# A change to a kernel

A Trainium2 kernel in raw Bass. Each change is traced through the code before it is run; then its result is given, and at the end why.

## The inputs

From the reference program:

~~~python
D_MODEL = 2048
BATCH = 1
SEQ = 256
DEPTH = 1
MEM_LEN = 256
HEAD_DIM = 64
RWKV_WIDTH = D_MODEL // 2
RWKV_HEADS = RWKV_WIDTH // HEAD_DIM
DECAY_LORA = max(32, int(round(1.8 * RWKV_WIDTH ** 0.5 / 32)) * 32)
AAA_LORA = max(32, int(round(1.8 * RWKV_WIDTH ** 0.5 / 32)) * 32)
GATE_LORA = max(32, int(round(0.6 * RWKV_WIDTH ** 0.8 / 32)) * 32)
GN_EPS = 64e-5
SWA_WIDTH = D_MODEL - RWKV_WIDTH
SWA_Q_HEADS = SWA_WIDTH // HEAD_DIM
SWA_KV_HEADS = max(1, SWA_Q_HEADS // 8)
SWA_GROUP = SWA_Q_HEADS // SWA_KV_HEADS
WINDOW = 128
BLOCK = 128
ROPE_THETA = 10000.0
SHIFT_COLS = 3 * RWKV_WIDTH + DECAY_LORA + AAA_LORA + GATE_LORA
SWA_COLS = SWA_WIDTH + 2 * SWA_KV_HEADS * HEAD_DIM
IN_COLS = SHIFT_COLS + SWA_COLS
XATTN_HEADS = 4
XATTN_HEAD_DIM = D_MODEL // XATTN_HEADS
D_FF = ((8 * D_MODEL // 3 + 255) // 256) * 256
RMS_EPS = 1e-6
NEG_INF = -1e30
kernel_name = 'hymba_rwkv7_swa_sink_macaron_layer'
~~~

The reference program's inputs, by name, type and shape:

~~~text
x: float32 [1, 256, 2048]
mem: float32 [1, 256, 2048]
f1_norm: float32 [1, 2048]
f1_gate: float32 [1, 2048, 5632]
f1_up: float32 [1, 2048, 5632]
f1_down: float32 [1, 5632, 2048]
mix_norm: float32 [1, 2048]
w_in: float32 [1, 2048, 4640]
b_in_attn: float32 [1, 1280]
rw_mu: float32 [1, 3360]
rw_w0: float32 [1, 1024]
rw_decay_up: float32 [1, 64, 1024]
rw_a0: float32 [1, 1024]
rw_aaa_up: float32 [1, 64, 1024]
rw_gate_up: float32 [1, 160, 1024]
rw_k_k: float32 [1, 1024]
rw_k_a: float32 [1, 1024]
rw_r_k: float32 [1, 16, 64]
rw_lnx_w: float32 [1, 1024]
rw_lnx_b: float32 [1, 1024]
attn_sinks: float32 [1, 16]
w_out: float32 [1, 2048, 2048]
b_out: float32 [1, 2048]
xa_norm: float32 [1, 2048]
mem_norm: float32 [1, 2048]
w_xq: float32 [1, 2048, 2048]
w_xkv: float32 [1, 2048, 4096]
w_xo: float32 [1, 2048, 2048]
f2_norm: float32 [1, 2048]
f2_gate: float32 [1, 2048, 5632]
f2_up: float32 [1, 2048, 5632]
f2_down: float32 [1, 5632, 2048]
final_norm: float32 [2048]
~~~

## The kernel

This version passes the check below. Parts that the changes do not touch are left out, as marked.

~~~python
from contextlib import ExitStack
import numpy as np
import concourse.bass as bass
from concourse import mybir
F32 = mybir.dt.float32
F32R = mybir.dt.float32r
ALU = mybir.AluOpType
ACT = mybir.ActivationFunctionType
AX_X = mybir.AxisListType.X
P = 128
D = 2048
T = 256
KT = D // P
# ... lines 14 to 18 left out
C = 1024
UN = C // P
# ... lines 21 to 25 left out
L = 64
# ... lines 27 to 29 left out
COLS = 2 * P
# ... lines 31 to 34 left out
STEPS = D_FF // COLS
# ... lines 36 to 105 left out
    def before(self, b, i=0, nb=0):
# ... lines 107 to 121 left out
def build(nc, A, out):
    W, B = Weights(), Blocks()
    full = [True] * 4
    V_UP1, B_UP1 = W.add(full, 2 * STEPS), B.add([0, 1], STEPS)
# ... lines 126 to 136 left out
    V_DOWN2, B_DOWN2 = W.add([True] * 11 + [False], 8), B.add([1, 0], 4)
    X1, MIX, MEM, XA, F2, FINAL = range(6)
    FILL_X, FILL_MIX, FILL_MEM, FILL_XA, FILL_F2 = range(5)
    ctx = ExitStack()
    with ctx:
# ... lines 142 to 144 left out
        def S(name):
            if name not in sems:
                sems[name] = ctx.enter_context(nc.semaphore(name))
            return sems[name]
        def need(eng, i, *names):
            for n in names:
                eng.wait_ge(S(n), i + 1)
# ... lines 152 to 160 left out
        sq = sb("sq", [P, 2, T])
        sqacc = sb("sqacc", [P, T])
        ones = sb("ones", [P, P])
        ident = sb("unit", [P, P])
        ms = sb("ms", [P, T])
        rstd = sb("rstd", [P, T])
        small = sb("small", [P, 152])
# ... lines 168 to 171 left out
        M = sb("M", [P, M_WORDS])
# ... lines 173 to 231 left out
        Yi = xview(1024, UN, P)
        gup = M[:, X0[0]:X0[0] + 2 * C].rearrange("p (a b) -> p a b", b=C)
# ... lines 234 to 238 left out
        Sc = view(512, UN, L)
# ... lines 240 to 244 left out
        KX = view(KT * T, KT, T)
        VX = view(2 * D, 2, D)
# ... lines 247 to 253 left out
        mid = ctx.enter_context(nc.psum_tensor("mid", [P, 4, 512], F32))
        bank = [mid[:, n, :] for n in range(4)]
        b8 = [bk.rearrange("p (u t) -> p u t", t=L) for bk in bank]
        b4 = [bk.rearrange("p (u t) -> p u t", t=P) for bk in bank]
        b2 = [bk.rearrange("p (u t) -> p u t", t=T) for bk in bank]
        two = [mid[:, 2 * n:2 * n + 2, :].rearrange("p b (u t) -> p (b u) t", t=P) for n in range(2)]
        dram_x = nc.dram_tensor("spill_x", (D, T), F32, kind="Internal").ap().rearrange("(t p) n -> p t n", p=P)
        dram_k = nc.dram_tensor("spill_k", (D, T), F32, kind="Internal").ap().rearrange("(t p) n -> p t n", p=P)
        dram_v = nc.dram_tensor("spill_v", (T, D), F32, kind="Internal").ap().rearrange("(t p) n -> p t n", p=P)
# ... lines 263 to 275 left out
        def pc(name, k=0):
            a = PCOL[name] + k
            return par[:, bass.ds(a, 1)] if not isinstance(a, int) else par[:, a:a + 1]
        def plain(eng):
            eng.sem_inc(S("passed"), 1)
        def per_unit(name):
            return par[:, PCOL[name]:PCOL[name] + UN].unsqueeze(2).to_broadcast([P, UN, L])
# ... lines 283 to 290 left out
        def load(sp, v, src, i=0, per=0):
            s, n = v % RING, W.uses(v, i, per)
            if W.count(v) > 1:
                sp.wait_ge(low_ready[s], n - 1)
                if not isinstance(i, int):
                    plain(sp)
            sp.dma_start(raw[:, s, :].rearrange("p (t n) -> p t n", n=src.shape[2]), src).then_inc(raw_landed[s], 16)
        def split_high(act, v, i=0, per=0):
            if W.missing(v):
                return
            s, n = v % RING, W.uses(v, i, per)
            act.wait_ge(raw_landed[s], 16 * n)
            if W.count(v) > 1:
                act.wait_ge(parts_used[s], n - 1)
            act.activation(parts[:, s, :, 0, :], raw[:, s, :].rearrange("p (t n) -> p t n", n=COLS), ACT.Copy)\
               .then_inc(high_ready[s], 1)
        def split_low(dve, v, i=0, per=0):
# ... lines 308 to 311 left out
            dve.tensor_tensor(parts[:, s, :, 1, :], raw[:, s, :].rearrange("p (t n) -> p t n", n=COLS),
                              parts[:, s, :, 0, :].bitcast(F32), ALU.subtract).then_inc(low_ready[s], 1)
        def ahead(split, eng, v, chunks, i=0, per=0):
            for j in range(chunks):
                split(eng, v + j + LEAD, i, per)
# ... lines 317 to 345 left out
        def copy_low(act, b, v_last, i=0, per=0):
            p = B.pair[b]
            act.wait_ge(parts_used[v_last % RING], W.uses(v_last, i, per))
            act.activation(low[:, p, :, :], acc[p][:, :, 1, :], ACT.Copy).then_inc(low_copied, 1)
        def add_low(dve, b, i=0, nb=0):
            p = B.pair[b]
            dve.wait_ge(low_copied, b + 1 + i * nb)
            dve.tensor_tensor(total[:, :, :], acc[p][:, :, 0, :], low[:, p, :, :], ALU.add).then_inc(bank_free[p], 1)
            dve.wait_ge(bank_free[p], 2 + B.before(b, i, nb))
        rb = rstd[:, :].unsqueeze(1).to_broadcast([P, 2, T])
        def fill_act(act, norm, gain, blk, src, fill):
            for e in range(2):
# ... lines 358 to 364 stand in the diff
            plain(act)
            act.activation(sq[:, :, :], src[:, bass.ds(2 * blk, 2), :], ACT.Square).then_inc(S("sq_ready"), 1)
        def fill_dve(dve, gain, blk, src, fill):
            dve.wait_ge(S("xs_high"), 8 * fill + blk + 1)
            for e in range(2):
                k = 2 * blk + e
                m = dve.scalar_tensor_tensor(xs[:, bass.ds(k, 1), 1, :], src[:, bass.ds(k, 1), :], pc(gain, k),
                                             xs[:, bass.ds(k, 1), 0, :].bitcast(F32), ALU.mult, ALU.subtract)
            m.then_inc(S("xs_ready"), 1)
        def filled(fill):
# ... lines 375 to 392 stand in the diff
                for e in range(2):
                    pe.matmul(to[:, 256 + e:257 + e], sqacc[:, e * P:(e + 1) * P], ones[:, 0:1],
                              start=True, stop=True)
            pe.matmul(to[:, 0:T], ones[:, :], sqacc[:, :], start=True, stop=True).then_inc(S("ms_ready"), 1)
        def norm_act(act, norm):
            act.wait_ge(S("ms_eps"), norm + 1)
            if norm == MEM:
                act.activation(small[:, 146:148], small[:, 144:146], ACT.Sqrt)
            act.activation(ms[:, :], ms[:, :], ACT.Sqrt).then_inc(S("root_ready"), 1)
        def norm_dve(dve, norm):
            dve.wait_ge(S("ms_ready"), norm + 1)
            to = bank[2 if norm == MEM else 0]
            if norm == MEM:
                dve.tensor_scalar(small[:, 144:146], to[:, 256:258], RMS_EPS, None, ALU.add)
            dve.tensor_scalar(ms[:, :], to[:, 0:T], RMS_EPS, None, ALU.add).then_inc(S("ms_eps"), 1)
            dve.wait_ge(S("root_ready"), norm + 1)
            if norm == MEM:
                dve.reciprocal(rcol[:, :], small[:, 146:148])
            dve.reciprocal(rstd[:, :], ms[:, :]).then_inc(S("dve_step"), 1)
# ... lines 412 to 415 left out
        def ffn_act(act, ffn, b0, v0, vend):
# ... lines 417 to 421 left out
            def up_part(b, v, step, i=0):
# ... lines 423 to 425 left out
                plain(act)
                act.activation(hs[:, bass.ds(step * 2, 2), 0, :], total[:, :, :], ACT.Copy)\
                   .then_inc(S("hidden_high"), 1)
            gate_part(b0, v0)
            with act.Fori(0, STEPS - 1) as i:
                ahead(split_high, act, v0 + 4, 4, i, 8)
                up_part(b0 + 1, v0 + 4, i, i)
                ahead(split_high, act, v0 + 8, 4, i, 8)
                gate_part(b0 + 2, v0 + 8, i)
            ahead(split_high, act, vend - 4, 4)
            up_part(b0 + 2 * STEPS - 1, vend - 4, STEPS - 1)
        def ffn_dve(dve, ffn, b0, v0, vend):
# ... lines 438 to 440 left out
            def up_part(b, step, i=0):
# ... lines 442 to 451 left out
                dve.tensor_tensor(hs[:, bass.ds(step * 2, 2), 1, :], total[:, :, :],
                                  hs[:, bass.ds(step * 2, 2), 0, :].bitcast(F32), ALU.subtract)\
                   .then_inc(S("hidden_split"), 1)
            gate_part(b0)
            with dve.Fori(0, STEPS - 1) as i:
                own.rounds(i, 2)
                ahead(split_low, dve, v0 + 4, 4, i, 8)
                up_part(b0 + 1, i, i)
                ahead(split_low, dve, v0 + 8, 4, i, 8)
                gate_part(b0 + 2, i)
            own.end(STEPS - 1)
            ahead(split_low, dve, vend - 4, 4)
            up_part(b0 + 2 * STEPS - 1, STEPS - 1)
        def ffn_pe(pe, ffn, b0, v0, vend, norm, fill):
            products(pe, b0, v0, 4, xs, filled(fill))
            norm_pe(pe, norm)
            with pe.Fori(0, STEPS - 1) as i:
# ... lines 469 to 475 left out
        def resid_act(act, res, b, v_last, blk, norm, gain, fill, i=0, per=0):
            copy_low(act, b, v_last, i, per)
            act.wait_ge(S("x_updated"), 8 * res + blk + 1)
            plain(act)
            if fill is None:
# ... lines 481 to 486 stand in the diff
            add_low(dve, b, i, nb)
            xx = x[:, bass.ds(2 * blk, 2), :]
            if bias:
                for e in range(2):
                    xe = x[:, bass.ds(2 * blk + e, 1), :]
                    m = dve.scalar_tensor_tensor(xe, total[:, e:e + 1, :], pc(bias, 2 * blk + e), xe, ALU.add, ALU.add)
# ... lines 493 to 495 left out
            dve.wait_ge(S("x_updated"), 8 * res + blk + 1)
            if fill is not None:
                fill_dve(dve, gain, blk, x, fill)
        @block.sync
        def _(sp):
            def cols(name):
                return A[name].rearrange("(t p) n -> p t n", p=P)
            def piece(w, j, c0):
                return w[:, KC * j:KC * (j + 1), c0:c0 + COLS] if isinstance(c0, int) else \
                    w[:, KC * j:KC * (j + 1), bass.ds(c0, COLS)]
            def ffn(v_up, v_down, pre):
                wg, wu, wd = cols(pre + "_gate"), cols(pre + "_up"), cols(pre + "_down")
                for j in range(8):
                    load(sp, v_up + j, piece((wg, wu)[j // 4], j % 4, 0))
                with sp.Fori(0, STEPS - 1) as i:
                    for j in range(8):
                        load(sp, v_up + 8 + j, piece((wg, wu)[j // 4], j % 4, i * COLS + COLS), i, 8)
                with sp.Fori(0, 8) as i:
                    for j in range(11):
                        load(sp, v_down + j, piece(wd, j, i * COLS), i, 12)
            def square(v, name, c0=0, order=(0, 1, 2, 3)):
                w = cols(name)
                with sp.Fori(0, 8) as i:
                    for j in range(4):
                        load(sp, v + j, piece(w, order[j], i * COLS + c0), i, 4)
            ffn(V_UP1, V_DOWN1, "f1")
            win = cols("w_in")
            for b in range(4):
                for j in range(4):
# ... lines 525 to 531 stand in the diff
                load(sp, V_LORA + j, piece(win, j, LORA_COL))
            for j in range(2):
                load(sp, V_TAIL + j, win[:, 8 * j:8 * j + 8, TAIL_COL:TAIL_COL + P])
            with sp.Fori(0, 12) as i:
                for j in range(4):
                    load(sp, V_RKV + j, piece(win, j, i * COLS), i, 4)
            wkv = cols("w_xkv")
            for j in range(4):
                load(sp, V_MEM + j, piece(wkv, j, 0))
            with sp.Fori(0, TC - 1) as c:
                for m in range(1, 5):
                    for j in range(4):
                        load(sp, V_MEM + 4 * m + j, piece(wkv, j, mem_block(m, c)[1] * COLS), c, 16)
            for m in range(1, 4):
                for j in range(4):
                    load(sp, V_MEM + 4 * m + j, piece(wkv, j, mem_block(m, TC - 1)[1] * COLS), TC - 1, 16)
            square(V_OUT, "w_out", 0, (2, 3, 0, 1))
# ... lines 549 to 556 stand in the diff
        def _(pool):
            pool.memset(small[:, 140:141], 0.0).then_inc(bank_free[0], 1)
            pool.memset(small[:, 141:142], 0.0).then_inc(bank_free[1], 1)
            pool.memset(small[:, 142:143], 0.0).then_inc(S("sq_added"), 1)
            pool.memset(ones[:, :], 1.0 / D).then_inc(S("ones_ready"), 1)
            sum_squares(pool, X1)
            sum_squares(pool, MIX)
# ... lines 564 to 572 stand in the diff
            pool.dma_start(daw[0:64, :], A["rw_decay_up"]).then_inc(S("rw_tables"), 16)
            pool.dma_start(daw[64:128, :], A["rw_aaa_up"]).then_inc(S("rw_tables"), 16)
            pool.wait_ge(S("swa_done"), 4)
            pool.dma_start(dram_q, q_all).then_inc(S("y_spilled"), 16)
            for m in (Bh, Kh, Abd, AakT, Pm):
                pool.memset(m, 0.0).then_inc(S("rw_cleared"), 1)
            for p in range(2):
# ... lines 580 to 590 stand in the diff
                    .then_inc(S("X_pairs"), 1)
                need(pool, c, "X_pairs")
                pool.tensor_tensor(Xi, Xi, ident[:, :].unsqueeze(1).to_broadcast([P, UN, P]), ALU.add)
                for n in range(5):
                    if n:
                        pool.wait_ge(S("P_done"), c * 5 + n)
                    a = rwc["level"][0] + n * P
                    pool.tensor_tensor(Am, Araw, rwt[:, a:a + P].unsqueeze(1).to_broadcast([P, UN, P]), ALU.mult)\
                        .then_inc(S("Am"), 1)
            with pool.Fori(0, TC - 1) as c:
                masks(c)
# ... lines 602 to 608 stand in the diff
            pool.dma_start(x[:, 0:8, :], dram_x[:, 0:8, :]).then_inc(S("x_back"), 16)
            need(pool, 3, "gate_done")
            pool.dma_start(x[:, 8:16, :], dram_x[:, 8:16, :]).then_inc(S("x_back"), 16)
# ... lines 612 to 622 stand in the diff
            if kind == "pe":
                chunk_products(eng, b, v - j % 4, j % 4, 4, xs, None, i, 8, 2)
            elif kind == "act":
                split_high(eng, v + LEAD, i, 8)
                if j % 4 == 3:
                    copy_low(eng, b, v, i, 8)
            else:
                split_low(eng, v + LEAD, i, 8)
                if j % 4 == 3:
                    add_low(eng, b, i, 2)
                    shift_in(eng)
                    for e in range(2):
                        k = i * 4 + 2 * n + e
                        m = eng.scalar_tensor_tensor(rkv[:, bass.ds(k, 1), :], up[:, e:e + 1, :], pc("mu", k),
# ... lines 637 to 644 left out
        def mem_chunk(eng, kind, c, m, j, tiles=range(KC)):
# ... lines 646 to 650 left out
            elif kind == "act":
                split_high(eng, v + j + LEAD, c, 16)
                if j == 3:
                    copy_low(eng, b, v + 3, c, 16)
            else:
                split_low(eng, v + j + LEAD, c, 16)
                if j == 3:
                    add_low(eng, b, c, 4)
                    eng.wait_ge(kv_spilled[odd_one], c * 32 + 16 * (m // 2 + 1))
                    by = rcol[:, :].unsqueeze(2).to_broadcast([P, 2, T]) if by_token else rb
                    eng.tensor_tensor((gate, up)[odd_one][:, :, :], total[:, :, :], by, ALU.mult)\
                       .then_inc(S("kv_out"), 1)
        def mem_store(act, c, m):
            by_token, col = mem_block(m, c)
            act.wait_ge(S("kv_out"), c * 4 + m + 1)
            if by_token:
                dst = dram_v[:, :, bass.ds((col - 8) * COLS, COLS)]
            else:
                dst = dram_k[:, bass.ds(col * 2, 2), :]
            act.dma_start(dst, (gate, up)[m % 2][:, :, :]).then_inc(kv_spilled[m % 2], 16)
        XSCALE = float(D // 4) ** -0.5
        xmax, xneg, xsum, xrec = (small[:, 112 + 4 * n:116 + 4 * n] for n in range(4))
        mx, negm, es, sums, rden = (small[:, 72 + 8 * n:80 + 8 * n] for n in range(5))
        def halves(eng, dst, src, name, mask=None, scale=None):
            for h in range(2):
                rows, co = slice(h * HD, h * HD + HD), slice(h * L, h * L + L)
                if mask is not None:
                    m = eng.tensor_tensor(dst[rows, :, co], src[rows, :, :],
                                          mask[rows, :].unsqueeze(1).to_broadcast([HD, UN, L]), ALU.mult)
                elif scale is not None:
                    m = eng.tensor_tensor(dst[rows, :, co], src[rows, :, :], scale[rows, :, :], ALU.mult)
                elif eng is nc.scalar:
                    m = eng.activation(dst[rows, :, co], src[rows, :, :], ACT.Copy)
                else:
                    m = eng.tensor_copy(dst[rows, :, co], src[rows, :, :])
            if name:
                m.then_inc(S(name), 1)
        def bcast(table):
            return table.unsqueeze(1).to_broadcast([P, UN, L])
        def odd(m, b, e):
            return m.rearrange("p (n two b) -> p n two b", two=2, b=b)[:, :, e, :]
# ... lines 692 to 708 stand in the diff
                for u in range(2):
                    ahead(split_high, act, V_DOWN1 + 12 * u, 12, i, 24)
                    resid_act(act, 0, B_DOWN1 + u, V_DOWN1 + 12 * u + 10, 2 * i + u, MIX, "mix_norm", FILL_MIX, i, 24)
            ahead(split_high, act, V_Q, 4)
            norm_act(act, MIX)
            copy_low(act, B_Q, V_Q + 3)
            for b in range(1, 4):
                ahead(split_high, act, V_Q + 4 * b, 4)
                copy_low(act, B_Q + b, V_Q + 4 * b + 3)
            ahead(split_high, act, V_KV, 4)
            copy_low(act, B_KV, V_KV + 3)
            ahead(split_high, act, V_LORA, 4)
            copy_low(act, B_LORA, V_LORA + 3)
            need(act, 0, "v_turned", "vpad_cleared")
            for g in range(2):
                vp = vpad[:, g, :].rearrange("p (b e n) -> p b e n", b=2, e=2)
                for e in range(2):
                    m = act.activation(vp[:, :, e, e * HD:(e + 1) * HD],
                                       bank[1].rearrange("p (b n) -> p b n", n=P)[:, 0:2, g * HD:(g + 1) * HD],
                                       ACT.Copy)
            m.then_inc(S("vpad_ready"), 1)
            need(act, 0, "k_selected")
            act.activation(kpad, mid[:, 2:4, :].rearrange("p b (u t) -> p (b u) t", t=T), ACT.Copy)\
               .then_inc(S("kpad_ready"), 1)
            ahead(split_high, act, V_TAIL, 4)
            copy_low(act, B_TAIL, V_TAIL + 1)
# ... lines 735 to 741 stand in the diff
                square(act, MEM, i * 2, x)
                rkv_chunk(act, "act", i, 2)
                need(act, i, "sinks_less_max")
                act.activation(es, es, ACT.Exp).then_inc(S("sink_exp"), 1)
                for h in range(4):
                    act.activation(sc[:, h, 0:128], sc[:, h, 0:128], ACT.Exp, bias=negm[:, h:h + 1],
# ... lines 748 to 753 left out
                square(act, MEM, i * 2 + 1, x)
                need(act, i, "probs_turned")
                act.activation(pt, mid[:, 0:3, :].rearrange("p b (u t) -> p (b u) t", t=P), ACT.Copy)\
# ... lines 757 to 759 left out
            def prepare(n, step):
                if step == 0:
                    ts = bass.ds(n * L, L)
                    if not isinstance(n, int):
                        plain(act)
                    act.activation(tzc, lora[:, 0, ts], ACT.Copy).then_inc(S("tz_copied"), 1)
                    need(act, n, "kk_raw")
                    act.activation(t2, kk, ACT.Square).then_inc(S("kk_sq"), 1)
                if step == 1:
# ... lines 769 to 773 left out
                    act.activation(t2, b8[0], ACT.Sqrt).then_inc(S("kk_norm"), 1)
                if step == 2:
                    need(act, n, "cum_ready")
                    act.activation(Wx[:, :, 1:65], cum, ACT.Exp, scale=-DECAY)
                    act.activation(Winv, cum, ACT.Exp, scale=DECAY).then_inc(S("W_ready"), 1)
            def turn(n, *parts):
                for part in parts:
                    dst, src = ((Araw, two[0]), (Bh, two[1]), (Kh, two[0]), (Vc, b8[2]))[part]
                    need(act, n, ("A_prod", "B_turned", "K_turned", "V_turned")[part])
                    act.activation(dst, src, ACT.Copy).then_inc(S(("A_ready", "BT_ready", "KT_ready", "Vc_ready")[part]), 1)
            def scaled_blocks(n, *parts):
                ts = bass.ds(n * L, L)
# ... lines 786 to 790 left out
            def solve(c, more):
                for n in range(5):
                    act.wait_ge(S("P_done"), c * 5 + n + 1)
                    act.activation(Pm, two[0], ACT.Copy).then_inc(S("P_ready"), 1)
# ... lines 795 to 807 left out
            def mem_split(g):
                last = V_RKV + 44 + g
                act.wait_ge(parts_used[last % RING], W.uses(last))
                for e in range(2):
                    fill_act(act, MEM, "mem_norm", 2 * g + e, x, FILL_MEM)
# ... lines 813 to 832 left out
            norm_act(act, MEM)
# ... lines 834 to 839 left out
            def round_(c, more):
                solve(c, more)
                need(act, c, "R_done")
                act.activation(Rc, b8[0], ACT.Copy).then_inc(S("R_ready"), 1)
                mem(c, 5)
                need(act, c, "U_done")
                act.activation(Uc, b8[1], ACT.Copy).then_inc(S("U_ready"), 1)
                mem(c, 6)
                need(act, c, "y_done")
                act.activation(cum, b8[2], ACT.Copy).then_inc(S("y_copied"), 1)
                mem(c, 7)
                need(act, c, "S_new")
                halves(act, Sbd, Sc, None)
                need(act, c, "y_centred")
                act.activation(t2, t1, ACT.Square).then_inc(S("y_sq"), 1)
                mem(c, 8)
                need(act, c, "y_var")
                act.activation(t2, t2, ACT.Sqrt).then_inc(S("y_root"), 1)
# ... lines 858 to 866 left out
            with act.Fori(0, TC - 1) as c:
# ... lines 868 to 871 left out
            for g in range(2):
                act.activation(hs[:, YT0 + 8 + 4 * g:YT0 + 12 + 4 * g, 0, :], y_swa[:, 4 * g:4 * g + 4, :], ACT.Copy)\
                   .then_inc(S("y_high"), 1)
            for g in range(4):
                act.wait_ge(S("y_gated"), g + 1)
                act.activation(hs[:, YT0 + 2 * g:YT0 + 2 * g + 2, 0, :], rkv[:, 2 * g:2 * g + 2, :], ACT.Copy)\
                   .then_inc(S("y_high"), 1)
            with act.Fori(0, 4) as i:
                for u in range(2):
                    ahead(split_high, act, V_OUT + 4 * u, 4, i, 8)
                    resid_act(act, 1, B_OUT + u, V_OUT + 4 * u + 3, 2 * i + u, XA, "xa_norm", FILL_XA, i, 8)
            ahead(split_high, act, V_XQ, 4)
            norm_act(act, XA)
            copy_low(act, B_XQ, V_XQ + 3)
            with act.Fori(0, 3) as i:
                for u in range(1, 3):
                    ahead(split_high, act, V_XQ + 4 * u, 4, i, 8)
                    copy_low(act, B_XQ + u, V_XQ + 4 * u + 3, i, 8)
            ahead(split_high, act, V_XQ + 28, 4)
            copy_low(act, B_XQ + 7, V_XQ + 31)
            def x_exp(h):
                act.wait_ge(S("x_negmax"), h + 1)
                for q in range(2):
                    k = 2 * (h % 2) + q
                    m = act.activation(SX[:, k, :], b2[h % 2][:, q, :], ACT.Exp, scale=XSCALE,
                                       bias=xneg[:, k:k + 1], accum_out=xsum[:, k:k + 1])
                m.then_inc(S("x_exp"), 1)
            def x_out(h):
                act.wait_ge(S("x_turned"), h + 1)
                act.activation(PX[:, 2 * (h % 2):2 * (h % 2) + 2, :], b2[2], ACT.Copy).then_inc(S("x_probs"), 1)
                for g in range(2):
                    act.wait_ge(S("o_done"), 2 * h + g + 1)
                    a = YT0 + 4 * h + 2 * g
                    act.activation(hs[:, a:a + 2, 0, :], b2[3 - g], ACT.Copy).then_inc(S("o_high"), 1)
# ... lines 906 to 910 left out
            with act.Fori(0, 4) as i:
                for u in range(2):
                    ahead(split_high, act, V_XO + 4 * u, 4, i, 8)
                    resid_act(act, 2, B_XO + u, V_XO + 4 * u + 3, 2 * i + u, F2, "f2_norm", FILL_F2, i, 8)
            ahead(split_high, act, V_UP2, 4)
            norm_act(act, F2)
            ffn_act(act, 1, B_UP2, V_UP2, V_DOWN2)
# ... lines 918 to 927 stand in the diff
            dve.wait_ge(S("par_landed"), 16)
            for b in range(8):
                dve.wait_ge(S(f"x_landed{b // 2}"), 16)
                fill_dve(dve, "f1_norm", b, x, FILL_X)
                if b % 2:
                    split_low(dve, V_UP1 + b // 2)
            ahead(split_low, dve, V_UP1 + 1, 3)
            norm_dve(dve, X1)
            ffn_dve(dve, 0, B_UP1, V_UP1, V_DOWN1)
            with dve.Fori(0, 4) as i:
                for u in range(2):
                    ahead(split_low, dve, V_DOWN1 + 12 * u, 12, i, 24)
                    resid_dve(dve, 0, B_DOWN1 + u, 2 * i + u, "mix_norm", FILL_MIX, 0.5, None, i, 2)
            ahead(split_low, dve, V_Q, 4)
            norm_dve(dve, MIX)
            def scaled(b, dst, bias, k, name):
# ... lines 944 to 947 left out
                dve.tensor_tensor(dst, dst, par[:, a:a + 2].unsqueeze(2).to_broadcast([P, 2, T]), ALU.add)\
                   .then_inc(S(name), 1)
            scaled(B_Q, q_all[:, 0:2, :], "b_q", 0, "q_in")
            for b in range(1, 4):
                ahead(split_low, dve, V_Q + 4 * b, 4)
                scaled(B_Q + b, q_all[:, 2 * b:2 * b + 2, :], "b_q", 2 * b, "q_in")
            ahead(split_low, dve, V_KV, 4)
            scaled(B_KV, k_v, "b_kv", 0, "kv_in")
            ahead(split_low, dve, V_LORA, 4)
            dve.wait_ge(S("swa_tables"), 16)
            need(dve, 0, "k_swapped", "kv_in")
            dve.tensor_tensor(ktmp, bank[0][:, 0:T], sc_("sin"), ALU.mult)
# ... lines 960 to 962 left out
            def lora_part(b, dst, ntiles, mu):
# ... lines 964 to 966 left out
                for e in range(ntiles):
                    m = dve.scalar_tensor_tensor(dst[:, e, :], up[:, e, :], pc(mu, e), shifted[:, e, 1:257],
                                                 ALU.mult, ALU.add)
                m.then_inc(S("lora_ready"), 1)
            lora_part(B_LORA, lora[:, 0:2, :], 2, "mu_lora")
            ahead(split_low, dve, V_TAIL, 4)
            lora_part(B_TAIL, lora[:, 2:3, :], 1, "mu_tail")
            need(dve, 0, "vpad_ready")
            with dve.Fori(0, 4) as i:
                own.rounds(i, 11)
                qi = q_all[:, bass.ds(i * 2, 2), :]
# ... lines 978 to 980 left out
                cosb = sc_("cos").unsqueeze(1).to_broadcast([P, 2, T])
                sinb = sc_("sin").unsqueeze(1).to_broadcast([P, 2, T])
# ... lines 983 to 987 left out
                dve.tensor_scalar(vg, vpad[:, bass.ds(i // 2, 1), :].rearrange("p a (b n) -> p (a b) n", n=P), 1.0, None,
# ... lines 989 to 991 left out
                for h in range(4):
                    dve.wait_ge(S("swa_scores"), i * 4 + h + 1)
                    m = dve.scalar_tensor_tensor(sc[:, h, :], bank[h][:, 0:384], HD ** -0.5, sc_("band"),
# ... lines 995 to 1000 left out
                sink = par[:, bass.ds(i * 4 + PCOL["sinks"], 4)].unsqueeze(1).to_broadcast([P, 2, 4])
# ... lines 1002 to 1014 left out
                dve.tensor_tensor(sc[:, :, 0:128], sc[:, :, 0:128], rden[:, 0:4].unsqueeze(2).to_broadcast([P, 4, 128]),
                                  ALU.mult)
                dve.tensor_tensor(sc[:, :, 128:384], sc[:, :, 128:384],
                                  rden[:, 4:8].unsqueeze(2).to_broadcast([P, 4, 256]), ALU.mult)\
# ... lines 1019 to 1085 left out
            def solve(c, more):
                for n, b in enumerate(LEVELS):
                    dve.wait_ge(S("Y_more"), c * 5 + n + 1)
                    yo = Yi.rearrange("p u (n two b) -> p (u n) two b", two=2, b=b)[:, :, 1, :]
                    dve.tensor_tensor(yo, yo, bank[2].rearrange("p (n b) -> p n b", b=b), ALU.add)\
                       .then_inc(S("Y_level"), 1)
                    if n < 4:
                        dve.wait_ge(S("X_more"), c * 4 + n + 1)
                        xo = Xi.rearrange("p u (n two b) -> p (u n) two b", two=2, b=b)[:, :, 0, :]
                        dve.tensor_tensor(xo, xo, bank[3].rearrange("p (n b) -> p n b", b=b), ALU.add)\
# ... lines 1096 to 1099 left out
            def round_(c, more):
                ts = bass.ds(c * L, L)
# ... lines 1102 to 1111 left out
                dve.tensor_tensor(Sc, Sc, b8[3], ALU.add).then_inc(S("S_sum"), 1)
                need(dve, c, "S_sum")
                dve.tensor_tensor(Sc, Sc, WL.unsqueeze(2).to_broadcast([P, UN, L]), ALU.mult).then_inc(S("S_new"), 1)
# ... lines 1115 to 1131 left out
                else:
                    mem(c, 9, 10, 11)
                    for g in range(2):
                        need(dve, g, "y_high")
                        t = slice(YT0 + 8 + 4 * g, YT0 + 12 + 4 * g)
# ... lines 1137 to 1177 left out
            scale_b(0)
            values(8, 9, 10, 11)
            take_k(0)
            values(12)
            mem_split(0)
            values(13)
# ... lines 1184 to 1197 stand in the diff
                round_(c, True)
            own.end(TC - 1)
            round_(TC - 1, False)
            for g in range(4):
                need(dve, g, "gate_done")
                dve.tensor_tensor(rkv[:, 2 * g:2 * g + 2, :], rkv[:, 2 * g:2 * g + 2, :], b2[g], ALU.mult)\
                   .then_inc(S("y_gated"), 1)
            for g in range(4):
                need(dve, 2 + g, "y_high")
                t = slice(YT0 + 2 * g, YT0 + 2 * g + 2)
# ... lines 1208 to 1210 left out
            with dve.Fori(0, 4) as i:
                for u in range(2):
                    ahead(split_low, dve, V_OUT + 4 * u, 4, i, 8)
                    resid_dve(dve, 1, B_OUT + u, 2 * i + u, "xa_norm", FILL_XA, 1.0, "b_out", i, 2)
            ahead(split_low, dve, V_XQ, 4)
            norm_dve(dve, XA)
            def x_query(b, blk, i=0):
                add_low(dve, b, i, 2)
                dve.tensor_tensor(QX[:, bass.ds(2 * blk, 2), :], total[:, :, :], rb, ALU.mult).then_inc(S("xq_ready"), 1)
            x_query(B_XQ, 0)
            with dve.Fori(0, 3) as i:
                for u in range(1, 3):
                    ahead(split_low, dve, V_XQ + 4 * u, 4, i, 8)
                    x_query(B_XQ + u, 2 * i + u, i)
            ahead(split_low, dve, V_XQ + 28, 4)
# ... lines 1226 to 1233 left out
            def x_norm(h):
# ... lines 1235 to 1238 left out
                dve.tensor_tensor(SX[:, k:k + 2, :], SX[:, k:k + 2, :],
                                  xrec[:, k:k + 2].unsqueeze(2).to_broadcast([P, 2, T]), ALU.mult)\
# ... lines 1241 to 1254 left out
            with dve.Fori(0, 4) as i:
                for u in range(2):
                    ahead(split_low, dve, V_XO + 4 * u, 4, i, 8)
                    resid_dve(dve, 2, B_XO + u, 2 * i + u, "f2_norm", FILL_F2, 1.0, None, i, 2)
            ahead(split_low, dve, V_UP2, 4)
            norm_dve(dve, F2)
            ffn_dve(dve, 1, B_UP2, V_UP2, V_DOWN2)
            with dve.Fori(0, 3) as i:
                for u in range(2):
                    ahead(split_low, dve, V_DOWN2 + 12 * u, 12, i, 24)
                    resid_dve(dve, 3, B_DOWN2 + u, 2 * i + u, None, None, 0.5, None, i, 2)
            for u in range(6, 8):
# ... lines 1267 to 1276 stand in the diff
            pe.wait_ge(S("ident_landed"), 16)
            ffn_pe(pe, 0, B_UP1, V_UP1, V_DOWN1, X1, FILL_X)
            with pe.Fori(0, 4) as i:
                for u in range(2):
                    products(pe, B_DOWN1 + u, V_DOWN1 + 12 * u, 11, hs, hidden(0), i, 24, 2)
            products(pe, B_Q, V_Q, 4, xs, filled(FILL_MIX))
# ... lines 1283 to 1288 left out
            need(pe, 0, "kv_in")
            pe.matmul(bank[0][:, 0:T], sc_("swap"), k_v[:, 0, :], start=True, stop=True).then_inc(S("k_swapped"), 1)
            for e in range(2):
                m = pe.transpose(bank[1][:, e * P:(e + 1) * P], k_v[:, 1, e * P:(e + 1) * P], ident[:, :])
# ... lines 1293 to 1298 left out
            for t in range(KT):
# ... lines 1300 to 1306 left out
                m = pe.matmul(acc[0][:, 0, 1, :], parts[:, s, a, 1, c0:c0 + P], xs[:, t, 0, :],
                              start=False, stop=t == KT - 1, skip_group_check=True)
# ... lines 1309 to 1313 left out
            with pe.Fori(0, 4) as i:
# ... lines 1315 to 1317 left out
                pe.matmul(bank[0], sc_("swap"), q_all[:, bass.ds(i * 2, 2), :], start=True, stop=True)\
# ... lines 1319 to 1321 left out
                for h in range(4):
                    kp = kpad[:, bass.ds(i // 2 * 2 + h % 2, 1), :]
                    pe.matmul(bank[h][:, 0:128], qg[:, h // 2, 0:128], kp[:, :, 0:128], start=True, stop=True)
                    pe.matmul(bank[h][:, 128:384], qg[:, h // 2, 128:256], kp[:, :, :], start=True, stop=True)\
# ... lines 1326 to 1328 left out
                for piece in range(3):
                    for h in range(4):
                        m = pe.transpose(bank[piece][:, h * P:(h + 1) * P], sc[:, h, piece * P:(piece + 1) * P],
# ... lines 1332 to 1335 left out
                for e in range(2):
                    for q in range(2):
                        terms = [(0, o, 0) for o in range(2)] if q == 0 else \
                            [(blk, o, 1 + blk) for o in range(2) for blk in range(2)]
                        for n, (blk, o, piece) in enumerate(terms):
                            m = pe.matmul(b2[3][:, e, q * P:(q + 1) * P], vg[:, 2 * blk + o, :],
# ... lines 1342 to 1353 left out
            def prepare(n, step):
                if step == 0:
                    need(pe, n, "tz_copied")
                    for h in range(2):
                        rows = slice(64 * h, 64 * h + 64)
# ... lines 1359 to 1362 left out
                if step == 1:
                    need(pe, n, "kk_sq")
                    pe.matmul(bank[0], rc("same_head"), t2, start=True, stop=True).then_inc(S("kk_sum"), 1)
# ... lines 1366 to 1387 left out
            def solve(c, more):
                need(pe, c, "KT_ready", "Vc_ready", "Y_init")
                for n, b in enumerate(LEVELS):
# ... lines 1391 to 1398 left out
                    units(lambda u: two[0][:, u, :], lambda u: Am[:, u, :], lambda u: Yi[:, u, :], "P_done")
# ... lines 1400 to 1408 left out
            def round_(c, more):
                solve(c, more)
                for u in range(UN):
                    pe.matmul(b8[0][:, u, :], Abd[:, u, :], Sc[:, u, :], start=True, stop=False, skip_group_check=True)
# ... lines 1413 to 1418 left out
                units(lambda u: b8[1][:, u, :], lambda u: Yi[:, u, :], lambda u: Rc[:, u, :], "U_done")
# ... lines 1420 to 1436 left out
                pe.matmul(bank[0], rc("same_head"), cum, start=True, stop=True).then_inc(S("y_sum"), 1)
                need(pe, c, "rkr", "S_sum")
                pe.matmul(bank[3], rc("same_head"), Rc, start=True, stop=True).then_inc(S("bonus_sum"), 1)
                mem(c, 8)
                need(pe, c, "y_sq")
                pe.matmul(bank[1], rc("same_head"), t2, start=True, stop=True).then_inc(S("y_sqsum"), 1)
# ... lines 1443 to 1476 left out
            norm_pe(pe, MEM)
            values(15)
            mem_chunk(pe, "pe", 0, 0, 0)
            mem_chunk(pe, "pe", 0, 0, 1)
            prod_a(0)
            mem_chunk(pe, "pe", 0, 0, 2)
            pe.wait_ge(S("ms_eps"), MEM + 1)
            turn_b(0)
# ... lines 1485 to 1496 stand in the diff
                    u = 2 * g + e
                    pe.matmul(b2[g][:, e, :], gup[:, 0, u * P:(u + 1) * P], lora[:, 1, :], start=True, stop=False,
                              skip_group_check=True)
                    m = pe.matmul(b2[g][:, e, :], gup[:, 1, u * P:(u + 1) * P], lora[:, 2, :], start=False, stop=True,
                                  skip_group_check=True)
# ... lines 1502 to 1504 left out
            with pe.Fori(0, 4) as i:
                for u in range(2):
                    products(pe, B_OUT + u, V_OUT + 4 * u, 4, hs, mixed, i, 8, 2, first_tile=YT0, order=(2, 3, 0, 1))
            products(pe, B_XQ, V_XQ, 4, xs, filled(FILL_XA))
            norm_pe(pe, XA)
            with pe.Fori(0, 3) as i:
# ... lines 1511 to 1517 stand in the diff
                    pe.wait_ge(S("x_exp"), h - 1)
                for q in range(2):
                    for t in range(4):
                        m = pe.matmul(b2[h % 2][:, q, :], QX[:, 4 * h + t, q * P:(q + 1) * P], KX[:, 4 * h + t, :],
                                      start=t == 0, stop=t == 3)
                m.then_inc(S("x_scores"), 1)
            def x_out(h):
# ... lines 1525 to 1533 left out
                for g in range(2):
                    for e in range(2):
                        a = h * 512 + (2 * g + e) * P
                        for t in range(2):
                            m = pe.matmul(b2[3 - g][:, e, :], VX[:, t, a:a + P], PX[:, 2 * (h % 2) + t, :],
# ... lines 1539 to 1548 left out
            with pe.Fori(0, 4) as i:
                for u in range(2):
                    products(pe, B_XO + u, V_XO + 4 * u, 4, hs, attended, i, 8, 2, first_tile=YT0)
            ffn_pe(pe, 1, B_UP2, V_UP2, V_DOWN2, F2, FILL_F2)
            with pe.Fori(0, 4) as i:
                for u in range(2):
                    products(pe, B_DOWN2 + u, V_DOWN2 + 12 * u, 11, hs, hidden(1), i, 24, 2)
            norm_pe(pe, FINAL)
def kernel(**inputs):
# ... lines 1558 to 1563 left out
    arrays, A = {}, {}
    def dram(name, a):
        arrays[name] = _np.ascontiguousarray(a)
        A[name] = nc.dram_tensor(name, a.shape, _mybir.dt.from_np(a.dtype), kind="ExternalInput").ap()
# ... lines 1568 to 1570 left out
    columns_of = {
# ... lines 1572 to 1576 left out
        "sinks": _np.broadcast_to(f["attn_sinks"][0], (P, 16)), "final_norm": tiles(f["final_norm"]),
    }
    for n in ("f1_norm", "mix_norm", "mem_norm", "xa_norm", "f2_norm"):
# ... lines 1580 to 1585 left out
    dram("mem_t", f["mem"][0].T)
# ... lines 1587 to 1590 left out
    build(nc, A, out)
    r = _run(nc, [arrays], core_ids=[0])
    return _np.ascontiguousarray(r.results[0]["out_t"].T).reshape(1, T, D)
~~~

## The check

Each version is built for the chip and then run in the instruction-level simulator with its race detector on. The run must end, and the outputs must be finite and agree with the reference within bounds. A version can fail by a data race, a semaphore race, a deadlock, NaN or inf, wrong values, a read of memory that it has not written, or a refusal by the build. The simulator fills memory that was never written with NaN and refuses most reads of bytes that still belong to an earlier tile. The race detector takes semaphore waits and drains, with what follows from them, as order. Queue order serves between TensorE's matmuls and transposes, except in the row-tile case below; on another engine it does not order a compute instruction's write after an earlier compute instruction's read, whatever the distance. It also counts as data races, when nothing orders them, two engines on one PSUM bank and 32-partition quadrant, reads included; two matmuls from different row tiles of one tiling mode into one bank and quadrant; and two Pool instructions in which different Q7 cores both read or both write the same 16 partitions, the cores being counted from each operand's start partition. A wait on an engine's compute instruction covers its earlier compute instructions. Most reads of SBUF or PSUM bytes last written under another tensor's name are refused, padding included.

## Change 1, to the kernel above

~~~diff
--- before.py
+++ after.py
@@ -358,7 +358,7 @@
                 k = 2 * blk + e
                 m = act.activation(xs[:, bass.ds(k, 1), 0, :], src[:, bass.ds(k, 1), :], ACT.Copy, scale=pc(gain, k))
             m.then_inc(S("xs_high"), 1)
-            if norm != MEM:
+            if norm not in (X1, MEM):
                 square(act, norm, blk, src)
         def square(act, norm, blk, src):
             act.wait_ge(S("sq_added"), 16 * norm + 2 * blk + 1)
@@ -375,18 +375,32 @@
             def ready(pe, j):
                 pe.wait_ge(S("xs_ready"), 8 * fill + 2 * (j + 1))
             return ready
-        def sum_squares(pool, norm):
-            if norm:
-                pool.wait_ge(S("ms_ready"), norm)
-            pool.memset(sqacc[:, :], 0.0).then_inc(S("sq_cleared"), 1)
-            pool.wait_ge(S("sq_cleared"), norm + 1)
-            with pool.Fori(0, 8) as blk:
+        def sum_squares(pool, norm, blocks=8, beside=None):
+            def block_squares(blk):
                 pool.wait_ge(S("sq_ready"), 8 * norm + blk + 1)
                 pool.tensor_tensor(sqacc[:, :], sqacc[:, :], sq[:, 0, :], ALU.add).then_inc(S("sq_added"), 1)
                 pool.wait_ge(S("sq_added"), 16 * norm + 2 * blk + 2)
                 pool.tensor_tensor(sqacc[:, :], sqacc[:, :], sq[:, 1, :], ALU.add).then_inc(S("sq_added"), 1)
                 pool.wait_ge(S("sq_added"), 16 * norm + 2 * blk + 3)
+            if norm:
+                pool.wait_ge(S("ms_ready"), norm)
+            pool.memset(sqacc[:, :], 0.0).then_inc(S("sq_cleared"), 1)
+            pool.wait_ge(S("sq_cleared"), norm + 1)
+            if beside:
+                for blk in range(blocks):
+                    beside(blk)
+                    block_squares(blk)
+            else:
+                with pool.Fori(0, blocks) as blk:
+                    block_squares(blk)
         def norm_pe(pe, norm):
+            if norm == FINAL:
+                pe.wait_ge(S("sq_added"), 16 * norm + 15)
+                pe.matmul(bank[0][:, 0:T], ones[:, :], sqacc[:, :], start=True, stop=False)
+                pe.wait_ge(S("sq_ready"), 8 * norm + 8)
+                pe.matmul(bank[0][:, 0:T], ones[:, :], sq[:, 0, :], start=False, stop=False)
+                pe.matmul(bank[0][:, 0:T], ones[:, :], sq[:, 1, :], start=False, stop=True).then_inc(S("ms_ready"), 1)
+                return
             pe.wait_ge(S("sq_added"), 16 * norm + 17)
             to = bank[2 if norm == MEM else 0]
             if norm == MEM:
@@ -481,6 +495,11 @@
                 act.wait_ge(S("sq_added"), 2 * (8 * norm + blk) + 1)
                 plain(act)
                 act.activation(sq[:, :, :], x[:, bass.ds(2 * blk, 2), :], ACT.Square).then_inc(S("sq_ready"), 1)
+                act.wait_ge(S("sq_ready"), 8 * norm + blk + 1)
+                plain(act)
+                for e in range(2):
+                    xe = x[:, bass.ds(2 * blk + e, 1), :]
+                    act.activation(xe, xe, ACT.Copy, scale=pc(gain, 2 * blk + e))
             else:
                 fill_act(act, norm, gain, blk, x, fill)
         def resid_dve(dve, res, b, blk, gain, fill, half, bias=None, i=0, nb=0):
@@ -525,7 +544,7 @@
                     load(sp, V_Q + 4 * b + j, piece(win, j, Q_COL + COLS * b))
                 if b == 0:
                     sp.wait_ge(S("x_updated"), 8)
-                    sp.dma_start(dram_x, x[:, :, :]).then_inc(S("x_spilled"), 16)
+                sp.dma_start(dram_x[:, 4 * b:4 * b + 4, :], x[:, 4 * b:4 * b + 4, :]).then_inc(S("x_spilled"), 16)
             for j in range(4):
                 load(sp, V_KV + j, piece(win, j, KV_COL))
             for j in range(4):
@@ -549,8 +568,11 @@
             square(V_XQ, "w_xq")
             square(V_XO, "w_xo")
             ffn(V_UP2, V_DOWN2, "f2")
-            for g in range(4):
-                sp.wait_ge(S("out_ready"), g + 1)
+            for g in (0, 1, 3, 2):
+                if g == 3:
+                    sp.wait_ge(S("last_out_ready"), 1)
+                else:
+                    sp.wait_ge(S("out_ready"), g + 1)
                 sp.dma_start(out_v[:, 4 * g:4 * g + 4, :], x[:, 4 * g:4 * g + 4, :]).then_inc(S("stored"), 16)
             sp.wait_ge(S("stored"), 64)
         @block.gpsimd
@@ -564,9 +586,13 @@
             pool.dma_start(swt, A["swa_consts"]).then_inc(S("swa_tables"), 16)
             pool.memset(vpad[:, :, :], 0.0).then_inc(S("vpad_cleared"), 1)
             pool.memset(shifted[:, :, 0:1], 0.0).then_inc(S("shift_cleared"), 1)
-            pool.wait_ge(S("x_spilled"), 16)
             pool.wait_ge(S("xs_ready"), 8 * FILL_MEM)
-            pool.dma_start(x[:, :, :], A["mem_t"].rearrange("(t p) n -> p t n", p=P)).then_inc(S("mem_landed"), 16)
+            mem_in = A["mem_t"].rearrange("(t p) n -> p t n", p=P)
+            pool.wait_ge(S("x_spilled"), 64)
+            for g in range(4):
+                if g:
+                    need(pool, (0, 0, 0, 1)[g], ("", "kv_in", "lora_ready", "lora_ready")[g])
+                pool.dma_start(x[:, 4 * g:4 * g + 4, :], mem_in[:, 4 * g:4 * g + 4, :]).then_inc(S("mem_landed"), 16)
             sum_squares(pool, MEM)
             pool.wait_ge(S("swa_probs"), 4)
             pool.dma_start(rwt, A["rw_consts"]).then_inc(S("rw_tables"), 16)
@@ -580,11 +606,11 @@
                 pool.memset(small[:, 148 + p:149 + p], 0.0).then_inc(kv_spilled[p], 16)
             pool.wait_ge(S("rw_tables"), 48)
             pool.wait_ge(S("xs_ready"), 8 * FILL_MEM + 4)
-            pool.memset(Yi, 0.0).then_inc(S("Y_cleared"), 1)
+            pool.memset(Yi, 0.0).then_inc(S("pool_cleared"), 1)
             pool.wait_ge(S("rkv_ready"), 12)
             pool.memset(Vbd, 0.0)
             pool.memset(Sbd, 0.0)
-            pool.memset(Sc, 0.0).then_inc(S("state_cleared"), 1)
+            pool.memset(Sc, 0.0).then_inc(S("pool_cleared"), 1)
             def masks(c):
                 need(pool, c, "A_ready")
                 pool.tensor_tensor(Xi, Araw, rc("pair").unsqueeze(1).to_broadcast([P, UN, P]), ALU.mult)\
@@ -602,7 +628,7 @@
             masks(TC - 1)
             pool.dma_start(y_swa, dram_q).then_inc(S("y_back"), 16)
             pool.wait_ge(S("P_done"), 5 * TC)
-            pool.memset(gup[0:96, 1, :], 0.0).then_inc(S("gup_cleared"), 1)
+            pool.memset(gup[0:96, 1, :], 0.0).then_inc(S("pool_cleared"), 1)
             pool.dma_start(gup[:, 0, :], A["rw_gate_up"][0:128, :]).then_inc(S("gup_landed"), 16)
             pool.dma_start(gup[96:128, 1, :], A["rw_gate_up"][128:160, :]).then_inc(S("gup_landed"), 16)
             need(pool, TC - 1, "U_done")
@@ -612,11 +638,17 @@
             need(pool, 5, "y_split")
             for p in range(2):
                 pool.wait_ge(kv_spilled[p], 16 * 9)
-            pool.dma_start(KX, dram_k).then_inc(S("kv_back"), 16)
-            pool.dma_start(VX, dram_v).then_inc(S("kv_back"), 16)
-            sum_squares(pool, XA)
+            def kv_piece(g):
+                k, v = slice(2 * g, 2 * g + 2), slice(COLS * g, COLS * (g + 1))
+                pool.dma_start(KX[:, k, :], dram_k[:, k, :]).then_inc(S("kv_back"), 16)
+                pool.dma_start(VX[:, :, v], dram_v[:, :, v]).then_inc(S("kv_back"), 16)
+            sum_squares(pool, XA, 8, kv_piece)
             sum_squares(pool, F2)
-            sum_squares(pool, FINAL)
+            sum_squares(pool, FINAL, 7)
+            pool.wait_ge(S("root_ready"), FINAL + 1)
+            pool.wait_ge(S("rstd_ready"), 1)
+            pool.tensor_tensor(x[:, 12:16, :], x[:, 12:16, :], rstd[:, :].unsqueeze(1).to_broadcast([P, 4, T]),
+                               ALU.mult).then_inc(S("last_out_ready"), 1)
         def rkv_chunk(eng, kind, i, j, n0=0):
             n = n0 + j // 4
             v, b = V_RKV + 4 * n0 + j, B_RKV + n
@@ -692,17 +724,26 @@
         @block.scalar
         def _(act):
             act.dma_start(par[:, :], A["params"]).then_inc(S("par_landed"), 16)
+            need(act, 0, "ones_ready")
+            act.activation(small[:, 150:151], ones[:, 0:1], ACT.Square)
             xin = A["x_t"].rearrange("(t p) n -> p t n", p=P)
             for g in range(4):
                 act.dma_start(x[:, 4 * g:4 * g + 4, :], xin[:, 4 * g:4 * g + 4, :]).then_inc(S(f"x_landed{g}"), 16)
             act.dma_start(ident[:, :], A["ident"]).then_inc(S("ident_landed"), 16)
             act.wait_ge(S("par_landed"), 16)
-            for b in range(8):
-                act.wait_ge(S(f"x_landed{b // 2}"), 16)
-                fill_act(act, X1, "f1_norm", b, x, FILL_X)
-                if b % 2:
-                    split_high(act, V_UP1 + b // 2)
-            ahead(split_high, act, V_UP1 + 1, 3)
+            for g in range(4):
+                act.wait_ge(S(f"x_landed{g}"), 16)
+                fill_act(act, X1, "f1_norm", 2 * g, x, FILL_X)
+                fill_act(act, X1, "f1_norm", 2 * g + 1, x, FILL_X)
+                split_high(act, V_UP1 + g)
+                if g:
+                    square(act, X1, 2 * g - 2, x)
+                    square(act, X1, 2 * g - 1, x)
+            split_high(act, V_UP1 + 4)
+            square(act, X1, 6, x)
+            square(act, X1, 7, x)
+            split_high(act, V_UP1 + 5)
+            split_high(act, V_UP1 + 6)
             norm_act(act, X1)
             ffn_act(act, 0, B_UP1, V_UP1, V_DOWN1)
             with act.Fori(0, 4) as i:
@@ -735,7 +776,7 @@
             need(act, 1, "lora_ready")
             act.activation(lora[0:64, 0, :], lora[0:64, 0, :], ACT.Tanh)
             act.activation(lora[:, 1:3, :], lora[:, 1:3, :], ACT.Sigmoid).then_inc(S("lora_act"), 1)
-            act.wait_ge(S("mem_landed"), 16)
+            act.wait_ge(S("mem_landed"), 64)
             with act.Fori(0, 4) as i:
                 for j in range(2):
                     rkv_chunk(act, "act", i, j)
@@ -918,10 +959,12 @@
             with act.Fori(0, 3) as i:
                 for u in range(2):
                     ahead(split_high, act, V_DOWN2 + 12 * u, 12, i, 24)
-                    resid_act(act, 3, B_DOWN2 + u, V_DOWN2 + 12 * u + 10, 2 * i + u, FINAL, None, None, i, 24)
+                    resid_act(act, 3, B_DOWN2 + u, V_DOWN2 + 12 * u + 10, 2 * i + u, FINAL, "final_norm", None, i, 24)
             for u in range(6, 8):
                 ahead(split_high, act, V_DOWN2 + 12 * u, 12)
-                resid_act(act, 3, B_DOWN2 + u, V_DOWN2 + 12 * u + 10, u, FINAL, None, None)
+                if u == 7:
+                    act.activation(small[:, 150:151], ones[:, 0:1], ACT.Sqrt)
+                resid_act(act, 3, B_DOWN2 + u, V_DOWN2 + 12 * u + 10, u, FINAL, "final_norm", None)
             norm_act(act, FINAL)
         @block.vector
         def _(dve):
@@ -1184,14 +1227,14 @@
             mem_split(1)
             values(14)
             mem_split(2)
-            need(dve, 0, "Y_cleared")
+            need(dve, 0, "pool_cleared")
             take_b(0)
             values(15)
             mem_split(3)
             norm_dve(dve, MEM)
             for j in range(4):
                 mem_chunk(dve, "dve", 0, 0, j)
-            need(dve, 0, "state_cleared")
+            need(dve, 1, "pool_cleared")
             take_v(0)
             with dve.Fori(0, TC - 1) as c:
                 own.rounds(c, 11)
@@ -1267,10 +1310,10 @@
                 ahead(split_low, dve, V_DOWN2 + 12 * u, 12)
                 resid_dve(dve, 3, B_DOWN2 + u, u, None, None, 0.5)
             norm_dve(dve, FINAL)
-            for k in range(KT):
-                m = dve.scalar_tensor_tensor(x[:, k, :], x[:, k, :], pc("final_norm", k), rstd[:, :], ALU.mult, ALU.mult)
-                if k % 4 == 3:
-                    m.then_inc(S("out_ready"), 1)
+            dve.sem_inc(S("rstd_ready"), 1)
+            for g in range(3):
+                dve.tensor_tensor(x[:, 4 * g:4 * g + 4, :], x[:, 4 * g:4 * g + 4, :],
+                                  rstd[:, :].unsqueeze(1).to_broadcast([P, 4, T]), ALU.mult).then_inc(S("out_ready"), 1)
         @block.tensor
         def _(pe):
             need(pe, 0, "ones_ready")
@@ -1485,12 +1528,12 @@
             turn_k(0)
             mem_chunk(pe, "pe", 0, 0, 3)
             turn_v(0)
-            need(pe, 0, "state_cleared")
+            need(pe, 1, "pool_cleared")
             with pe.Fori(0, TC - 1) as c:
                 round_(c, True)
             round_(TC - 1, False)
             pe.wait_ge(S("gup_landed"), 32)
-            need(pe, 0, "gup_cleared")
+            need(pe, 2, "pool_cleared")
             need(pe, TC - 1, "bonus", "y_var")
             for g in range(4):
                 for e in range(2):
@@ -1511,7 +1554,7 @@
                 for u in range(1, 3):
                     products(pe, B_XQ + u, V_XQ + 4 * u, 4, xs, None, i, 8, 2)
             products(pe, B_XQ + 7, V_XQ + 28, 4, xs)
-            pe.wait_ge(S("kv_back"), 32)
+            pe.wait_ge(S("kv_back"), 256)
             def x_scores(h):
                 pe.wait_ge(S("xq_ready"), 2 * h + 2)
                 if h >= 2:
~~~

### Trace

1. The hunks, in order.
- 358: `fill_act` no longer squares for X1.
- 375: `sum_squares` gains `blocks` and `beside`; `norm_pe` FINAL sums `sqacc`, `sq[:,0]`, `sq[:,1]` in `bank[0]`; `sq_added`, `sq_ready`, `ms_ready`.
- 481: `resid_act` final branch waits on `sq_ready` and scales `x` in place by the gain.
- 525: spill of `x` in four DMAs on `x_spilled`.
- 549: store order 0, 1, 3, 2; new `last_out_ready`.
- 564: `mem_t` loaded into `x` in four DMAs on `mem_landed`.
- 580, 602: three clear semaphores merged into `pool_cleared`.
- 612: `KX`/`VX` reload in 16 DMAs on `kv_back`; FINAL with 7 blocks; Pool scales `x[:, 12:16]` by `rstd` after `root_ready` and `rstd_ready`.
- 692: dummy Square into `small[:, 150:151]`; X1 squares reordered.
- 735: `mem_landed` wait 64.
- 918: gain "final_norm" passed; dummy Sqrt into `small[:, 150:151]`.
- 1184, 1485: waits on `pool_cleared`.
- 1267: `dve.sem_inc(S("rstd_ready"), 1)`; three scalings on `out_ready`.
- 1511: `kv_back` wait 256.

2. X1 squares. `sq_added` starts at 1 from the Pool memset. Square blk waits `2*blk + 1`; Pool adds two per block, giving 3 after block 0 and 17 after block 7. ACT issues squares 0,1 at g=1, 2,3 at g=2, 4,5 at g=3, then 6,7: eight in order, each on blocks whose `x_landed` was already waited on. Pool needs only `sq_ready`, so no cycle with `split_high` arises. `ahead(..., V_UP1 + 1, 3)` is replaced by `+4, +5, +6`; this equals the old set if LEAD is 3, which fits chunks 0..3 being split directly. LEAD is defined in lines left out.

3. FINAL sums (norm 5). Pool runs 7 blocks: `sq_added` reaches 81 + 14 = 95 = `16*5 + 15`, the PE wait. ACT square of block 7 waits `2*(40+7)+1` = 95, so `sq` is free of Pool's reads before it is rewritten. That square takes `sq_ready` to 48 = `8*5 + 8`, the second PE wait. One group, `start=True` first, 256 columns in `bank[0]`. The counts agree.

4. In-place gain. The Square reads `x` block blk; `act.wait_ge(S("sq_ready"), 8 * norm + blk + 1)` orders the in-place Copy after that read. These Copies carry no increment. Who reads them next? DVE's scalings follow `dve.wait_ge(S("root_ready"), 6)`, raised by the ACT Sqrt that comes after all of them, and a wait on an engine's compute instruction covers its earlier compute instructions. Pool waits `root_ready` at FINAL + 1 = 6 as well. The `x` side of both final scalings is ordered.

5. Spill and reload of `x`. b=0 waits `x_updated` 8 on SP, and the DMAs at b=1..3 are issued later on the same sequencer. Four DMAs give 64; Pool waits for 64, the full total. `xs_ready` at `8 * FILL_MEM` = 16 is kept. g=1 needs `kv_in` ≥ 1, g=2 `lora_ready` ≥ 1, g=3 `lora_ready` ≥ 2. Does a cycle form? DVE's `lora_part` calls come before `need(dve, 0, "vpad_ready")`; Pool's `swt`, `vpad` and `shifted` setup precede these waits; ACT waits `mem_landed` only after its own `need(act, 1, "lora_ready")`. No producer depends on the load. ACT waits 64, the total of four DMAs.

6. `pool_cleared`. Increments in Pool program order: `Yi` (1), `Sc` (2), `gup` (3). Could different increments meet the wait for 1? The `Sc` memset is on the same engine, after `pool.wait_ge(S("rkv_ready"), 12)`; the `gup` memset comes after `P_done` at `5 * TC`, which PE reaches only after its wait for 2. DVE waits 1 then 2, PE waits 2 then 3, matching `need(..., i)` = i+1. Whether completion of two Pool memsets can swap, the Trainium skill does not say beyond per-core FIFO; this stays a possible semaphore finding only.

7. `kv_back`. Eight pieces of two DMAs: k = 0:2 … 14:16 covers KT = 16; v = 0:256 … 1792:2048 covers D. 16 × 16 = 256, the PE wait, the full total. The first piece still follows `y_split` and `kv_spilled` waits. `beside` runs in a Python loop, so the slices are static.

8. Dummy activations. `small` has 152 columns; 150 is in range, and the printed users take 72–127, 140–142, 144–149. The source `ones[:, 0:1]` is written before `ones_ready`, which ACT waits on; Pool's memset has no dependence on ACT. The second write at u == 7 is a write after a write on ACT, with many waited increments of ACT between. Nothing reads the column.

9. `rstd` read by Pool. The writer is `dve.reciprocal(rstd[:, :], ms[:, :]).then_inc(S("dve_step"), 1)`. The lines after it in `norm_dve`, 412 to 415, are left out; the passing code reads `rstd` on DVE directly after `norm_dve`, and the reciprocal increments `dve_step`, which points to a self-wait there through `own`, but the line is not printed. Pool's waits: `root_ready` ≥ 6 comes from ACT and precedes the reciprocal, so it does not cover `rstd`. The cover must come from `rstd_ready`, raised by `dve.sem_inc`, which is not attached to the reciprocal. The Trainium skill, "PSUM — Partial Sum Buffer", states that an increment made by a sequencer instruction can fire once earlier work is dispatched, before it completes. So `sem_inc` alone does not order the write. It does if DVE's sequencer has passed a wait on `dve_step` for this reciprocal. Is such a wait forced by the printed code? The check orders a DVE read after a DVE write only by waits and drains, with what follows from them; the passing version's first final `scalar_tensor_tensor` read `rstd` with no printed wait or drain between, and `x_query` reads `rb` after `add_low`'s own wait. The final case has no other wait, so the passing result implies a wait, likely on `dve_step`, or a drain at the end of `norm_dve`. One doubt remains: the kernel's `plain(eng)` is a `sem_inc` placed after waits so that a wait rides on it, which suggests a wait attaches to the next instruction; here that is the `sem_inc`, which then fires after the reciprocal completes. On that reading the order holds.

10. The Pool scaling itself. Operands are SBUF only, 128 partitions from partition 0, so each core keeps its own 16 partitions. It writes tiles 12–15, DVE writes 0–11; both only read `rstd`. Values: x·gain·rstd, with squares taken before the gain, as before.

11. Stores. g=0 waits `out_ready` 1, g=1 waits 2, g=3 waits `last_out_ready` 1, g=2 waits 3; DVE raises three. `stored` totals 64.

12. Semaphore count. Removed: `Y_cleared`, `state_cleared`, `gup_cleared`. Added: `pool_cleared`, `rstd_ready`, `last_out_ready`. The number is unchanged, and no buffer grows.

13. Weighing. All counts close and no cycle appears. The riskiest new access is Pool's read of `rstd`, ordered by `pool.wait_ge(S("rstd_ready"), 1)` together with the likely `dve_step` wait (or drain) that the passing final read implies; should that chain not carry through `sem_inc`, a data race would come first. Behind it rank the shared `pool_cleared` and the split DMAs on shared semaphores, each waited at full total. The forecast is a pass.

Verdict before the run: it passes the check (chance of passing: 66 in 100).

### Result

The version passed the check.

## Why change 1 passed

A near version failed with a data race:

~~~text
RaceCondition: Single-core race (core 0)
WRITE(M) without proper synchronization with prior op READ(M) which is Activation instruction #1263, but this WRITE is only synchronized with Activation instructions through #1262.
Prior Instruction I-2762 : ACT Activation out=[dt.float32@sq_set:[[512, 128], [1, 512]]] in=[dt.float32@M_set:R[Activation_tmp_2760][[27632, 128], [1, 512]], 0, 1, 0] func=ActivationFunctionType.Square  update:S[sq_ready]++1
[cut]
~~~

From that version to this one:

~~~diff
--- before.py
+++ after.py
@@ -496,4 +496,6 @@
                 plain(act)
                 act.activation(sq[:, :, :], x[:, bass.ds(2 * blk, 2), :], ACT.Square).then_inc(S("sq_ready"), 1)
+                act.wait_ge(S("sq_ready"), 8 * norm + blk + 1)
+                plain(act)
                 for e in range(2):
                     xe = x[:, bass.ds(2 * blk + e, 1), :]
~~~

The tightest place is the final branch of `resid_act`. The Square reads two tiles of `x` into `sq`, and the new in-place `act.activation(xe, xe, ACT.Copy, scale=...)` then overwrites those tiles on the same engine. The deciding rule comes from the check's description: outside TensorE, queue order does not order a compute instruction's write after an earlier compute instruction's read.

`act.wait_ge(S("sq_ready"), 8 * norm + blk + 1)` supplies the order. With FINAL = 5 it asks for 41 at block 0 and 48 at block 7, which is the value each block's own Square raises.

The near version lacks that wait and the `plain(act)` after it. Its message names the reader: I-2762, a Square into `sq` of 512 elements (2 × 256) that increments `sq_ready`, Activation #1263. The write is synchronized only through #1262. The writer is cut from the message and is likely the first in-place Copy; `x` likely lies in `M`, but its definition is not printed.

The original kernel has the same Square. There ACT did not rewrite `x`, and DVE's final scaling followed `root_ready`.

The Trainium skill, "VectorE: DVE Perf Modes", measures stale same-engine reads after writes. This write after a read on ScalarE was not run on a chip.

The trace in hindsight. Step 4 decided it, closing the in-place gain with the `sq_ready` wait whose absence failed the near version; step 13 ranked Pool's `rstd` read as riskier.

Three steps rested on left-out lines. Step 2 inferred LEAD = 3. Step 9 inferred a `dve_step` wait at the end of `norm_dve` and guessed that it carries through `sem_inc`. Step 8's "Nothing reads the column" holds only for printed code, since the definition of the two-column `rcol` is not printed.

The pass settles, for the simulator only, that Pool's `rstd` read is ordered (step 9) and that the shared `pool_cleared` raises no semaphore race (step 6).

To carry over. When a change adds an in-place ScalarE write directly after a ScalarE instruction that reads the same bytes, check for a wait on that reader's own increment, and recount its value for the first and last block. The check does not accept queue order there.
